# A change to a kernel

A Trainium2 kernel in raw Bass. Each change is traced through the code before it is run; then its result is given, and at the end why.

## The inputs

From the reference program:

~~~python
D_MODEL = 2048
BATCH = 1
SEQ = 256
DEPTH = 1
GDN_HEADS = 8
GDN_HEAD_DIM = 128
GDN_WIDTH = GDN_HEADS * GDN_HEAD_DIM
CONV_WIDTH = 4
GDN_CHUNK = 64
MOBA_HEADS = 8
MOBA_HEAD_DIM = 128
MOBA_WIDTH = MOBA_HEADS * MOBA_HEAD_DIM
MOBA_BLOCK = 256
MOBA_TOPK = 3
MOBA_QCHUNK = 128
NORM_EPS = 1e-6
NEG_INF = -1e30
SPLITS = (3 * GDN_WIDTH, GDN_WIDTH, GDN_HEADS, GDN_HEADS, 3 * MOBA_WIDTH, MOBA_WIDTH, D_MODEL, D_MODEL)
IN_WIDTH = 3 * GDN_WIDTH + GDN_WIDTH + 2 * GDN_HEADS + 3 * MOBA_WIDTH + MOBA_WIDTH + 2 * D_MODEL
D_MIX = D_MODEL
ROPE_THETA = 10000.0
RMS_EPS = 1e-6
NEG_INF_2 = -1e30
TINY = 1e-30
Q_BLOCK = 128
WIDTH_A = D_MIX // 2
HEAD_DIM_A = 128
N_HEADS_A = WIDTH_A // HEAD_DIM_A
N_KV_A = 2
GROUP_A = N_HEADS_A // N_KV_A
KV_A = N_KV_A * HEAD_DIM_A
CMP_BLOCK = 32
CMP_STRIDE = 16
CMP_HIDDEN = 256
SEL_BLOCK = 64
SEL_TOPK = 16
SEL_Q_CHUNK = 32
WIN_A = 512
FORCE_SCORE = 1e4
WIDTH_B = D_MIX - WIDTH_A
HEAD_DIM_B = 64
N_HEADS_B = WIDTH_B // HEAD_DIM_B
def setup_inputs(seed=0):
    out = dict(first_inputs(seed))
    for name, value in second_inputs(seed + 1).items():
        if name != "x":
            out[name + "_2"] = value
    return out
def setup_inputs(seed=0):
    import zlib
    import numpy as np
    out = dict(_drawn_inputs(seed))
    spreads = {}
    factors = {'cmp_k_w1_2': 3.62,
     'cmp_k_w2_2': 3.755,
     'cmp_k_pos_2': 8.0,
     'cmp_v_pos_2': 7.268,
     'sinks_2': 33.8,
     'norm_g_2': 8.0,
     'final_g_2': 32.793}
    for name, (base, spread) in spreads.items():
        noise = np.random.default_rng([zlib.crc32(name.encode()), seed]).standard_normal(out[name].shape)
        drawn = base * np.exp(spread * noise) if base else spread * noise
        out[name] = __import__('jax').numpy.asarray(drawn.astype(out[name].dtype))
    for name, factor in factors.items():
        out[name] = (out[name] * factor).astype(out[name].dtype)
    return out
~~~

## The kernel

This version passes the check below. Parts that the changes do not touch are left out, as marked.

~~~python
from contextlib import ExitStack
import numpy as np
import concourse.bass as bass
from concourse import mybir
F32 = mybir.dt.float32
F32R = mybir.dt.float32r
BF16 = mybir.dt.bfloat16
ALU = mybir.AluOpType
ACT = mybir.ActivationFunctionType
AXX = mybir.AxisListType.X
P = 128
SEQ = 256
# ... lines 13 to 17 left out
COLS = 512
# ... lines 19 to 37 left out
    def event(self, *key):
        self.n += self.step
        assert key not in self.seen, (self.name, key)
        self.seen[key] = self.n
        return self.sem, self.step
    def after(self, *key):
        if self.known is None:
            return self.sem, 1
        return self.sem, self.known[key]
class Group:
    def __init__(self, name, weight, col, lhs, kt=KT, cols=COLS, kind="proj"):
        self.name, self.weight, self.col, self.lhs, self.kt, self.cols, self.kind = name, weight, col, lhs, kt, cols, kind
def groups():
    z, mo = 3 * GDN_W, 4 * GDN_W + 2 * HEADS
    mz, ga = mo + 3 * 1024, mo + 4 * 1024
    gb = ga + D
    out = []
    for h in range(2):
        for n, part in enumerate("qkv"):
            out.append(Group(("conv", part, h), "w_in", n * GDN_W + h * COLS, "h1", kind="channels"))
    for h in range(2):
        out.append(Group(("z", h), "w_in", z + h * COLS, "h1"))
    for h in range(2):
        for n, part in enumerate("qkv"):
            out.append(Group(("moba", part, h), "w_in", mo + n * 1024 + h * COLS, "h1",
                             kind="proj" if part == "v" else "channels"))
    for h in range(2):
        out.append(Group(("mz", h), "w_in", mz + h * COLS, "h1"))
    def gates(c):
        out.append(Group(("ga", c), "w_in", ga + c * COLS, "h1"))
        out.append(Group(("gb", c), "w_in", gb + c * COLS, "h1"))
    def branches(c):
        out.append(Group(("ua", c), "w_branch_a", c * COLS, "oa", kt=8))
        out.append(Group(("ub", c), "w_branch_b", c * COLS, "ob", kt=8))
    gates(0)
    gates(1)
    branches(0)
    branches(1)
    gates(2)
    branches(2)
    gates(3)
    branches(3)
    for c in range(4):
        out.append(Group(("wo", c), "w_out", c * COLS, "merged"))
    out.append(Group(("kcv",), "w_in_2", 1024, "h2"))
    out.append(Group(("qa", 0), "w_in_2", 0, "h2"))
    out.append(Group(("ksv",), "w_in_2", 1536, "h2"))
    out.append(Group(("kwv",), "w_in_2", 2048, "h2"))
    out.append(Group(("kvb",), "w_in_2", 4632, "h2", cols=256))
    out.append(Group(("qb", 0), "w_in_2", 3608, "h2"))
    out.append(Group(("qa", 1), "w_in_2", 512, "h2"))
    out.append(Group(("cmp", "k"), "cmp_k_w1_2", 0, "blk", kt=CMP_L, cols=256, kind="cmp"))
    out.append(Group(("qb", 1), "w_in_2", 3608 + COLS, "h2"))
    out.append(Group(("cmp", "v"), "cmp_v_w1_2", 0, "blk", kt=CMP_L, cols=256, kind="cmp"))
    for h in range(2):
        out.append(Group(("za", h), "w_in_2", 2560 + h * COLS, "h2"))
    for h in range(2):
        out.append(Group(("zb", h), "w_in_2", 4888 + h * COLS, "h2"))
    for c in range(4):
        out.append(Group(("w2", c), "w_out_2", c * COLS, "y"))
    return out
GROUPS = groups()
PIECES = []
END = {}
for _g, _group in enumerate(GROUPS):
    _n = PIECE_KT * COLS // _group.cols
    _own = [(_g, _k, _n, _k == 0, _k + _n == _group.kt) for _k in range(0, _group.kt, _n)]
# ... lines 105 to 111 stand in the diff
    if _piece[4]:
        END[GROUPS[_piece[0]].name] = _no
TICKS = len(PIECES)
LAST = 40
def plan():
    steps = [[] for _ in range(TICKS + LAST)]
    def at(tick, *step):
        steps[tick].append(step)
    for n in (2, 3):
        at(n - 2, "scale_x", n)
        for t in range(NT):
            at(n - 2, "flip", "h1", n, t)
    for n in range(4):
        at(n + 1, "sq1", n)
    at(5, "norm1")
    at(6, "small_rows")
    at(6, "r1_row")
    at(12, "ba_split")
    at(20, "few_rows", "ba")
    at(21, "ba")
    at(22, "softplus")
    at(23, "gates")
    at(24, "gcum")
    at(25, "exp_gcum")
    at(26, "beta_gcum")
    for h in range(2):
        for part in "qkv":
            c = END[("conv", part, h)]
            at(c + 1, "raw_out", part, h)
            at(c + 2, "conv", part, h, 0)
            at(c + 3, "conv", part, h, 1)
            at(c + 4, "conv_silu", part, h)
            at(c + 5, "conv_back", part, h)
            at(c + 6, "token_out", part, h)
            if part != "v":
                at(c + 8, "qk_flip", part, h)
                at(c + 9, "qk_out", part, h)
    base = END[("conv", "v", 1)] + 8
    for h in range(2):
        for t in range(NT):
            s = base + 4 * t
            at(s, "gu", h, t)
            at(s + 1, "gram", h, t)
            at(s + 2, "decay", h, t)
            at(s + 3, "tri", h, t)
            at(s + 4, "tri_flip", h, t)
            at(s + 5, "invert_first", h, t)
            for n in range(2, LEVELS + 1):
                at(s + 8 + 3 * (n - 2), "invert_y", h, t, n)
                at(s + 9 + 3 * (n - 2), "invert_t", h, t, n)
                if n < LEVELS:
                    at(s + 10 + 3 * (n - 2), "invert_flip", h, t, n)
        s = base + 29
        for n in range(5):
            at(s + n, "delta", h, n)
        at(s + 5, "delta_norm", h)
        for t in range(NT):
            at(s + 7, "flip", "oa", h, t)
        base += 33
    base = s + 8
    for h in range(2):
        at(END[("z", h)] + 1, "z_out", h)
    for h in range(2):
        for part in "qk":
            at(END[("moba", part, h)] + 1, "m_out", part, h)
        at(END[("moba", "v", h)] + 1, "m_v", h)
        at(END[("mz", h)] + 1, "mz_out", h)
    s = max(base, END[("mz", 1)] + 2)
    for h in range(2):
        for t in range(NT):
            for n in range(5):
                at(s + n, "att", "m", h, t, n)
            at(s + 5, "flip", "ob", h, t)
            s += 4
    for c in range(4):
        at(END[("ga", c)] + 1, "gate_out", "a", c)
        at(END[("gb", c)] + 1, "gate_out", "b", c)
        at(END[("ua", c)] + 1, "branch", "a", c)
        at(END[("ub", c)] + 1, "branch", "b", c)
        for t in range(NT):
            at(END[("ub", c)] + 3, "flip", "merged", c, t)
        at(END[("wo", c)] + 1, "y_out", c)
    c = END[("wo", 3)]
    steps[c] += steps[c + 1]
    steps[c + 1] = []
    at(c, "residual", 0)
    at(c, "residual", 1)
    for n in range(4):
        for t in range(NT):
            at(c + n, "flip", "h2", n, t)
        if n in (1, 2):
            at(c + n, "residual", n + 1)
        at(c + 2 + n, "sq2", n)
    at(c + 5, "ag_split")
    at(c + 6, "norm2")
    at(c + 6, "few_rows", "ag")
    at(c + 7, "ag")
    at(c + 8, "head_gates")
# ... lines 210 to 216 stand in the diff
        at(END[("cmp", part)] + 1, "cmp_rows", part)
        at(END[("cmp", part)] + 2, "cmp_fold", part)
        at(END[("cmp", part)] + (6 if part == "k" else 4), "cmp_out", part)
    s = END[("ksv",)] + 5
    def attend(start, kind, h):
        for t in range(NT):
            for n in range(5):
                at(start + 4 * t + n, "att", kind, h, t, n)
        return start + 4 * NT
    s = attend(max(END[("ksv",)], END[("qa", 0)]) + 4, "s", 0)
    s = attend(max(s, END[("kwv",)] + 4), "w", 0)
    s = max(s, END[("kvb",)] + 4, END[("qb", 0)] + 4)
    s = attend(attend(s, "b", 0), "b", 1)
    s = max(s, END[("qa", 1)] + 4)
    s = attend(attend(s, "s", 1), "w", 1)
    s = max(s + 1, END[("cmp", "v")] + 5)
    for t in range(NT):
        for n in range(5):
            at(s + n, "catt", t, n)
        s += 5
    s = max(s, END[("qb", 1)] + 4)
    first = s
    s = attend(attend(s, "b", 2), "b", 3)
    for n, (name, h) in enumerate((("za", 0), ("za", 1), ("zb", 0), ("zb", 1))):
        c = END[(name, h)]
        at(c + 1, "z2_out", n)
        gate = max(c + 2, first + 1) if n < 2 else max(c + 2, first + 1 if n == 2 else s + 1)
        at(gate, "y_gate", n)
        turn = gate + 2
        while first <= turn < s and (turn - first) % 4 not in (1, 2):
            turn += 1
        for t in range(NT):
            at(turn, "flip", "y", n, t)
    for c in range(4):
        at(END[("w2", c)] + 1, "y2_out", c)
    at(END[("w2", 3)] + 2, "finish")
    return steps
PLAN = plan()
def constants():
    i, j = np.arange(P)[:, None], np.arange(P)[None, :]
    f = np.float32
    out = {"ident": (i == j).astype(f), "upto": (i <= j).astype(f)}
    level = []
    for n in range(1, LEVELS + 1):
        m = 2 ** (n - 1)
        level.append(((i // (2 * m) == j // (2 * m)) & (j // m % 2 == 1) & (i // m % 2 == 0)).astype(f))
    below = (i > j).astype(f)
    out["levels"] = np.ascontiguousarray(np.stack([below, level[0].T] + level, 1))
    causal = np.where(j <= i, 0.0, NEG).astype(f)
    out["masks"] = np.ascontiguousarray(np.concatenate(
        [np.zeros((P, P), f), causal, np.where(j > i, 0.0, NEG).astype(f), causal], 1))
    s = np.arange(SEQ)
    ok = (np.arange(N_CMP) * 16 + 31)[None, :] <= s[:, None]
    cm = np.stack([np.where(ok, 0.0, NEG), ok.astype(f)], 1).astype(f)
    out["cmask"] = np.ascontiguousarray(cm.reshape(NT, P, 2, N_CMP).transpose(1, 2, 0, 3))
    rope = []
    for d in (128, 64):
        inv = f(10000.0) ** (-np.arange(0, d, 2, dtype=f) / f(d))
        ang = (s.astype(f)[:, None] * inv[None, :].astype(f)).astype(f).astype(np.float64)
        cos, sin = np.cos(ang), np.sin(ang)
        both = np.stack([np.concatenate([cos, cos], 1), np.concatenate([-sin, sin], 1)], 0).astype(f)
        rope.append(both.reshape(2, NT, P, d).transpose(2, 0, 1, 3))
    out["rope_a"], out["rope_b"] = (np.ascontiguousarray(r) for r in rope)
    return out
def build(nc, known, ins, out):
    ctx = ExitStack()
    with ctx:
# ... lines 284 to 327 left out
        tot = bit(NT)
# ... lines 329 to 379 left out
        merged = arena("merged", [P, NT, COLS], F32, 96)
# ... lines 381 to 427 left out
        dve_did = signal("dve_did")
        pool_did = signal("pool_did")
        flip_source = signal("flip_source")
# ... lines 431 to 435 left out
        LHS = {"h1": (h_hi, h_lo), "h2": (h_hi, h_lo), "oa": (oa_hi, oa_lo), "ob": (ob_hi, ob_lo),
               "merged": (m_hi, m_lo), "y": (m_hi, m_lo)}
        def flip_bank(name, n, t):
            return {"oa": 3 * t, "ob": 3, "y": 2 + t}.get(name, (2 * n + t) % AUX)
        def acc_of(tick):
            return acc[:, PIECES[tick][0] % 2]
# ... lines 442 to 472 left out
        def piece_source(no):
            g, k0, n, _, _ = PIECES[no]
# ... lines 475 to 477 left out
        def piece_view(buf, no):
            g, _, n, _, _ = PIECES[no]
# ... lines 480 to 496 left out
                load(no)
            loads = [
                (rows_in[0:96, 0], ins["conv_w"][0].rearrange("j (i c) -> (j i) c", c=P)),
                (rows_in[0:CMP_L, 1], ins["cmp_k_pos_2"][0]),
                (rows_in[CMP_L:2 * CMP_L, 1], ins["cmp_v_pos_2"][0]),
                (ba_raw[:, :, 0:16], ins["w_in"][0][:, 4 * GDN_W:4 * GDN_W + 16].rearrange("(k p) c -> p k c", p=P)),
                (dt_row, ins["dt_bias"][0].partition_broadcast(P)),
                (alog_row, ins["a_log"][0].partition_broadcast(P)),
                (upto[:], ins["upto"]),
            ]
            for n, (to, source) in enumerate(loads):
                sp.dma_start(to, source).then_inc(*const_ready.event(n))
            loads = [
                (levels[:], ins["levels"]),
                (masks[:], ins["masks"].rearrange("p (a b) -> p a b", a=2)),
                (cmask[:], ins["cmask"]),
                (rope_a[:], ins["rope_a"]),
                (rope_b[:], ins["rope_b"]),
                (gnorm_w[:], ins["gdn_norm_w"][0].partition_broadcast(P)),
                (sink_row, ins["sinks_2"][0].partition_broadcast(P)),
                (w2s["k"][:], ins["cmp_k_w2_2"][0].rearrange("(k p) c -> p k c", p=P)),
                (w2s["v"][:], ins["cmp_v_w2_2"][0].rearrange("(k p) c -> p k c", p=P)),
            ]
            for n, (to, source) in enumerate(loads):
                sp.dma_start(to, source).then_inc(*block2_rows.event(n))
            for no in range(RAW_SLOTS, TICKS):
                load(no)
            store = out[0].rearrange("(t p) d -> p t d", p=P)
            for m in range(2):
                for t in range(NT):
                    cols = slice(m * D // 2, (m + 1) * D // 2)
                    sp.wait_ge(*(act_did, dve_did)[t].after("finish", m))
                    sp.dma_start(store[:, t, cols], y3[:, t, cols]).then_inc(*stored.event(m, t))
            sp.wait_ge(*stored.after(1, NT - 1))
        @block.gpsimd
        def _(pool):
            n_chain = [0]
            def link(ins_):
                n_chain[0] += 1
                ins_.then_inc(pool_chain, 1)
                pool.wait_ge(pool_chain, n_chain[0])
            link(pool.memset(half[:], -0.5))
            pool.memset(ones[:], 1.0).then_inc(*pool_did.event("ones"))
            def root(dst, src, scale, key, times=None):
                n = dst.shape[-1]
                link(pool.tensor_scalar(dst, src, scale, EPS, ALU.mult, ALU.add))
                last = pool.tensor_tensor(dst, dst, half[:, 0:n], ALU.pow)
                if times is not None:
                    link(last)
                    last = pool.tensor_scalar(dst, dst, times, None, ALU.mult)
                last.then_inc(*pool_did.event(*key))
            def norm1():
                pool.wait_ge(*dve_did.after("sum1"))
                root(r1, tot, 1.0 / D, ("r1",))
            def token_out(part, h):
                if part != "v":
                    pool.wait_ge(*dve_did.after("ssq", part, h))
                    root(rnorm, ssq, 1.0, ("rnorm", part, h), SCALE if part == "q" else None)
            def delta_norm(h):
                pool.wait_ge(*dve_did.after("delta_ssq", h))
                root(rnorm, ssq, 1.0 / P, ("delta_rnorm", h))
# ... lines 558 to 564 stand in the diff
                    for n in range(4):
                        for t in range(NT):
                            pool.wait_ge(*flip_filled.after("merged", n, t))
                    pool.dma_start(ba_raw[:], ins["w_in_2"][0][:, 3584:3608].rearrange("(k p) c -> p k c", p=P)).then_inc(
                        *ba_ready.event(0))
            def residual(n):
                if n == 0:
                    pool.wait_ge(*dve_did.after("sumy"))
                    root(ry, tot, 1.0 / D, ("ry",))
                if n == 3:
                    pool.wait_ge(*dve_did.after("x2", 3))
                    pool.dma_start(scratch.rearrange("(t p) d -> p t d", p=P), x2[:]).then_inc(*spilled.event(0))
            def norm2():
                pool.wait_ge(*dve_did.after("sum2"))
                root(r2, tot, 1.0 / D, ("r2",))
                pool.wait_ge(*flip_filled.after("h2", 3, 1))
                pool.memset(kz[:], 0.0).then_inc(*pool_did.event("kz"))
            def att(kind, h, t, n):
                if (kind, h, t, n) == ("w", 1, 1, 4):
                    pool.wait_ge(*dve_did.after("catt", 1))
                    pool.dma_start(x3[:], scratch.rearrange("(t p) d -> p t d", p=P)).then_inc(*x3_ready.event(0))
                if (kind, h, t, n) == ("b", 3, 1, 4):
                    pool.wait_ge(*pe_did.after("att", "b", 3, 1, 4))
                    pool.dma_start(last_row[:], ins["final_g_2"].partition_broadcast(P)).then_inc(*last_ready.event(0))
            def finish():
                pool.wait_ge(*dve_did.after("sum3"))
                root(r3, tot, 1.0 / D, ("r3",))
            steps = {"token_out": token_out, "delta_norm": delta_norm, "branch": branch,
                     "norm1": norm1, "norm2": norm2, "residual": residual, "att": att, "finish": finish}
            for tick in range(TICKS + LAST):
                for name, *args in PLAN[tick]:
                    if name in steps:
                        steps[name](*args)
        @block.scalar
        def _(act):
            n_chain = [0]
            def link(ins_):
                n_chain[0] += 1
                ins_.then_inc(act_chain, 1)
                act.wait_ge(act_chain, n_chain[0])
            def split(no):
                slot = no % SPLIT_SLOTS
                act.wait_ge(*raw_ready[no % RAW_SLOTS].after(no))
                if no >= SPLIT_SLOTS:
                    act.wait_ge(*used.after(no - SPLIT_SLOTS))
                n = PIECES[no][2] * GROUPS[PIECES[no][0]].cols
                act.activation(hi_w[slot][:, 0:n], raw_w[no % RAW_SLOTS][:, 0:n], ACT.Copy).then_inc(
                    *hi_ready.event(no))
            def scaled(dst, source, r, func, last):
                for t in range(NT):
                    i = act.activation(dst[:, t], source[:, t], func, scale=r[:, t:t + 1])
                i.then_inc(*last)
            def squares(sources, key):
                for m, (source, to) in enumerate(sources):
                    last = act.activation(junk[:], source, ACT.Square, accum_out=to)
                    if m < len(sources) - 1:
                        link(last)
                last.then_inc(*act_did.event(*key))
                act.wait_ge(*act_did.after(*key))
            def flip(name, n, t):
                b = flip_bank(name, n, t)
# ... lines 626 to 692 left out
            def tri_flip(h, t):
                act.wait_ge(*pe_did.after("tri_flip", h, t))
                act.activation(chain[t]["low_t"][:], aux[:, 3].rearrange("p (i c) -> p i c", c=P), ACT.Copy).then_inc(
                    *act_did.event("tri_flip", h, t))
            def invert_flip(h, t, n):
                if n <= BLOCK_LEVELS:
                    return
                act.wait_ge(*pe_did.after("invert_flip", h, t, n))
                act.activation(blocks_of(chain[t]["inv"], n, 0), half_bank(1, n), ACT.Copy).then_inc(
                    *act_did.event("invert_flip", h, t, n))
            def delta(h, n):
                bank_to = {0: (0, delta_u), 1: (1, delta_s), 3: (1, delta_u)}
                if n in bank_to:
                    b, to = bank_to[n]
                    act.wait_ge(*pe_did.after("delta", h, n))
                    act.activation(to[:], aux[:, b].rearrange("p (i c) -> p i c", c=P), ACT.Copy).then_inc(
                        *act_did.event("delta", h, n))
            def delta_norm(h):
                act.wait_ge(*dve_did.after("delta", h, 4))
                act.activation(delta_sq[:], k_tok[:, :, quad(h)], ACT.Square).then_inc(*act_did.event("delta_sq", h))
            def z_out(h):
                a = acc_of(END[("z", h)])
                act.wait_ge(*used.after(END[("z", h)]))
                if h == 0:
                    act.wait_ge(*dve_did.after("ssq", "k", 1))
                for t in range(NT):
                    i = act.activation(zs[:, t, quad(h)], a[:, t].rearrange("p (i c) -> p i c", c=P), ACT.Silu,
                                       scale=r1[:, t:t + 1])
                i.then_inc(*act_did.event("z", h))
            def m_v_(h):
                a = acc_of(END[("moba", "v", h)])
                act.wait_ge(*used.after(END[("moba", "v", h)]))
                for t in range(NT):
                    i = act.activation(m_v[:, t, quad(h)], a[:, t].rearrange("p (i c) -> p i c", c=P), ACT.Copy,
                                       scale=r1[:, t:t + 1])
                i.then_inc(*act_did.event("m_v", h))
            def mz_out(h):
                a = acc_of(END[("mz", h)])
                act.wait_ge(*used.after(END[("mz", h)]))
                for t in range(NT):
                    i = act.activation(mzs[:, t, quad(h)], a[:, t].rearrange("p (i c) -> p i c", c=P), ACT.Silu,
                                       scale=r1[:, t:t + 1])
                i.then_inc(*act_did.event("mz", h))
            def att(kind, h, t, n):
                k = (t + 1) * P
                if n == 2:
                    act.wait_ge(*dve_did.after("max", kind, h, t))
                    sc = SCALE_B if kind == "b" else SCALE
                    if kind == "b":
                        act.activation(esink[:, 0:QUAD], esink[:, 0:QUAD], ACT.Exp)
                    for i in range(QUAD):
                        e = act.activation(att_s[:, i * k:(i + 1) * k], att_s[:, i * k:(i + 1) * k], ACT.Exp,
                                           bias=nmx[:, i:i + 1], scale=sc, accum_out=den[:, i:i + 1])
                    e.then_inc(*act_did.event("exp", kind, h, t))
                if n == 3:
                    act.wait_ge(*pe_did.after("att", kind, h, t, 3))
                    if att_before[(kind, h, t)]:
                        act.wait_ge(*pe_did.after(*att_before[(kind, h, t)]))
                    act.activation(att_p[:, 0:t + 1], aux[:, 2:3 + t], ACT.Copy).then_inc(
                        *act_did.event("att_p", kind, h, t))
            def gate_out(ab, c):
# ... lines 754 to 760 stand in the diff
                act.wait_ge(*used.after(END[("wo", c)]))
                for t in range(NT):
                    if t:
                        act.wait_ge(*dve_did.after("y_out", c, t))
                    squares([(a[:, t], sumy[:, t * 4 + c:t * 4 + c + 1])], ("y_out", c, t))
            def sq2(n):
                act.wait_ge(*dve_did.after("x2", n))
                cols = slice(n * COLS, (n + 1) * COLS)
                squares([(x2[:, t, cols], sum2[:, t * 4 + n:t * 4 + n + 1]) for t in range(NT)], ("sq2", n))
            def ag_split():
                act.wait_ge(*ba_ready.after(0))
                act.activation(ag_parts[:, :, 0], ba_raw[:], ACT.Copy).then_inc(*act_did.event("ag_hi"))
            def head_gates():
                act.wait_ge(*pe_did.after("ag"))
                act.wait_ge(*pool_did.after("r2"))
                for t in range(NT):
                    i = act.activation(head_gate[:, t * 24:(t + 1) * 24], aux[:, 0, t * 24:(t + 1) * 24], ACT.Sigmoid,
                                       scale=r2[:, t:t + 1])
                i.then_inc(*act_did.event("head_gates"))
            def rope(*name):
                a = acc_of(END[name])
                half_ = COLS // 2
                to = {"kcv": rot[2][:, :, half_:COLS], "ksv": v2["vs"], "kwv": v2["vw"], "kvb": vb}.get(name[0])
                if to is None:
                    return
                act.wait_ge(*dve_did.after("rope_read", *name))
                act.wait_ge(*pool_did.after("kz"))
                w = P if name[0] == "kvb" else half_
                for t in range(NT):
                    s = a[:, t, w:2 * w]
                    if name[0] != "kcv":
                        s = s.rearrange("p (k c) -> p k c", k=2)
                    i = act.activation(to[:, t], s, ACT.Copy, scale=r2[:, t:t + 1])
                i.then_inc(*act_did.event("values", *name))
            def rope_flip(*name):
                act.wait_ge(*pe_did.after("rope_flip", *name))
                s = aux[:, 2:4].rearrange("p b (i c) -> p (b i) c", c=SEQ)
                if name[0] in ("qa", "qb"):
                    if name[0] == "qa":
                        to = qa_t[:, quad(name[1])]
                    else:
                        to = qb_t[name[1]][:]
                        act.wait_ge(*dve_did.after("blocks", "v"))
                        if name[1] == 1:
                            act.wait_ge(*used.after(END[("cmp", "v")]))
                    i = act.activation(to, s, ACT.Copy)
                elif name[0] == "kcv":
                    act.activation(kt2["kc"][:], s[:, 0:2], ACT.Copy)
                    i = act.activation(kt2["vc"][:], s[:, 2:4], ACT.Copy)
                elif name[0] == "kvb":
                    act.activation(kz[0:64, :, 0], s[0:64, 0:2], ACT.Copy)
                    i = act.activation(kz[64:P, :, 1], s[64:P, 0:2], ACT.Copy)
                else:
                    i = act.activation(kt2[name[0][0:2]][:], s[:, 0:2], ACT.Copy)
                i.then_inc(*act_did.event("rope_flip", *name))
            def blocks_split(part):
                act.wait_ge(*dve_did.after("blocks", part))
                act.activation(blk_parts[part][:, :, 0], blk[part][:].rearrange("p l i c -> p l (i c)"),
                               ACT.Copy).then_inc(*act_did.event("blocks_hi", part))
            def cmp_rows_(part):
                a = acc_of(END[("cmp", part)])
# ... lines 822 to 848 left out
            def z2_out(n):
# ... lines 850 to 852 left out
                if n == 0:
                    act.wait_ge(*pe_did.after("rope_flip", "qb", 1))
                if n >= 2:
                    act.wait_ge(*flip_source.after("y", n - 2))
# ... lines 857 to 871 left out
            steps = {"sq1": sq1, "few_rows": few_rows, "ba_split": ba_split, "softplus": softplus, "exp_gcum": exp_gcum, "sq2": sq2,
# ... lines 873 to 877 left out
                     "rope": rope, "rope_flip": rope_flip, "blocks_split": blocks_split, "cmp_rows": cmp_rows_,
# ... lines 879 to 887 left out
        def _(dve):
# ... lines 889 to 893 left out
            def split(no):
                slot = no % SPLIT_SLOTS
                dve.wait_ge(*hi_ready.after(no))
                n = PIECES[no][2] * GROUPS[PIECES[no][0]].cols
# ... lines 898 to 935 left out
            def scale_x(n):
                cols = slice(n * COLS, (n + 1) * COLS)
                for t in range(NT):
                    dve.wait_ge(*x_ready[n // 2 * 2 + t].after(0))
                    dve.tensor_tensor(xw[:, t, cols], x_in[:, t, cols], acc[:, n // 2, n % 2], ALU.mult).then_inc(
                        *flip_source.event("h1", n, t))
            def norm1():
                dve.wait_ge(*act_did.after("sq1", 3))
                dve.tensor_reduce(tot, tiles(sum1, 4), AXX, ALU.add).then_inc(*dve_did.event("sum1"))
# ... lines 945 to 961 left out
            def raw_out(part, h):
# ... lines 963 to 966 left out
                else:
                    dve.wait_ge(*dve_did.after("r1_row"))
                    dve.wait_ge(*act_did.after("sq1", 3))
                    dve.wait_ge(*flip_source.after("h1", 3, 1))
# ... lines 971 to 1092 left out
            def delta_norm(h):
# ... lines 1094 to 1104 left out
                last.then_inc(*flip_source.event("oa", h))
# ... lines 1106 to 1108 left out
                    z = zs[:, t, quad(h)]
                    last = dve.tensor_tensor(z, z, over_heads(gnorm_w[:]), ALU.mult)
                link(last)
            def att(kind, h, t, n):
                k = (t + 1) * P
                s = att_s[:, 0:QUAD * k].rearrange("p (i c) -> p i c", c=k)
                if n == 1:
                    dve.wait_ge(*pe_did.after("att", kind, h, t, 0))
                    if att_before[(kind, h, t)]:
                        dve.wait_ge(*pe_did.after(*att_before[(kind, h, t)][:-1], 3))
                    ps = aux[:, 0:2].rearrange("p b c -> p (b c)")[:, 0:QUAD * k].rearrange("p (i c) -> p i c", c=k)
                    mask = masks[:, 1 if kind == "b" else 0, SEQ - k:SEQ]
                    link(dve.tensor_tensor(s, ps, over_heads(mask), ALU.add))
                    link(dve.tensor_reduce(mx[:, 0:QUAD], s, AXX, ALU.max))
                    if kind == "b":
                        sinks = sink_row[:, quad(h)]
                        link(dve.scalar_tensor_tensor(mx[:, 0:QUAD], mx[:, 0:QUAD], SCALE_B, sinks, ALU.mult, ALU.max))
                        dve.tensor_tensor(esink[:, 0:QUAD], sinks, mx[:, 0:QUAD], ALU.subtract)
                    dve.tensor_scalar(nmx[:, 0:QUAD], mx[:, 0:QUAD], -1.0 if kind == "b" else -SCALE, None,
                                      ALU.mult).then_inc(*dve_did.event("max", kind, h, t))
                if n == 4:
                    dve.wait_ge(*act_did.after("exp", kind, h, t))
                    d, r = den[:, 0:QUAD], rden[:, 0:QUAD]
                    if kind == "b":
                        link(dve.tensor_tensor(d, d, esink[:, 0:QUAD], ALU.add))
                    link(dve.reciprocal(r, d))
                    if kind in "sw":
                        dve.wait_ge(*act_did.after("head_gates"))
                        o = t * 24 + h * QUAD * 3
                        gate = head_gate[:, o:o + QUAD * 3].rearrange("p (i b) -> p i b", b=3)[:, :, 1 if kind == "s" else 2]
                        link(dve.tensor_tensor(r, r, gate, ALU.mult))
                    dve.wait_ge(*pe_did.after("att", kind, h, t, 4))
                    w = 64 if kind == "b" else P
                    o = aux[:, 2, 0:QUAD * w].rearrange("p (i c) -> p i c", c=w)
                    if kind == "m":
                        to = att_o[:].rearrange("p (i c) -> p i c", c=P)
                        if att_before[(kind, h, t)]:
                            dve.wait_ge(*flip_filled.after("ob", *att_before[(kind, h, t)][2:4]))
                        link(dve.tensor_tensor(to, o, over_cols(r), ALU.mult))
                        dve.wait_ge(*act_did.after("mz", h))
                        dve.tensor_tensor(to, to, mzs[:, t, quad(h)], ALU.mult).then_inc(*flip_source.event("ob", h, t))
                        return
                    to = oa_tok if kind in "sw" else ob_tok
                    to = to[:, t, h * QUAD * w:(h + 1) * QUAD * w].rearrange("p (i c) -> p i c", c=w)
                    if kind == "w":
                        for i in range(QUAD):
                            last = dve.scalar_tensor_tensor(to[:, i], o[:, i], r[:, i:i + 1], to[:, i], ALU.mult, ALU.add)
                    else:
                        last = dve.tensor_tensor(to, o, over_cols(r, w), ALU.mult)
                    last.then_inc(*dve_did.event("att", kind, h, t))
            def branch(ab, c):
                a = acc_of(END[("u" + ab, c)])
                dve.wait_ge(*act_did.after("gate_out", ab, c))
                dve.wait_ge(*used.after(END[("u" + ab, c)]))
                to = sg[ab][c % 2]
                last = dve.tensor_tensor(to[:], to[:], a, ALU.mult)
                if ab == "a":
                    last.then_inc(*dve_did.event("branch", ab, c))
                    return
                last.then_inc(*dve_did.event("branch_mult", c))
                dve.wait_ge(*dve_did.after("branch_mult", c))
# ... lines 1170 to 1177 stand in the diff
                dve.wait_ge(*used.after(END[("wo", c)]))
                cols = slice(c * COLS, (c + 1) * COLS)
                for t in reversed(range(NT)):
                    if t == 0:
                        dve.wait_ge(*act_did.after("y_out", c, t))
                    dve.tensor_tensor(y1[:, t, cols], a[:, t], post_row[:, cols], ALU.mult).then_inc(
                        *dve_did.event("y_out", c, t))
            def residual(n):
                if n == 0:
                    dve.wait_ge(*act_did.after("y_out", 3, 1))
                    dve.tensor_reduce(tot, tiles(sumy, 4), AXX, ALU.add).then_inc(*dve_did.event("sumy"))
                    dve.wait_ge(*pool_did.after("ry"))
                    dve.wait_ge(*dve_did.after("y_out", 3, 0))
                cols = slice(n * COLS, (n + 1) * COLS)
                for t in range(NT):
                    last = dve.scalar_tensor_tensor(x2[:, t, cols], y1[:, t, cols], ry[:, t:t + 1], x2[:, t, cols],
                                                    ALU.mult, ALU.add)
                last.then_inc(*dve_did.event("x2", n))
                dve.wait_ge(*dve_did.after("x2", n))
                for t in range(NT):
                    dve.tensor_tensor(y1[:, t, cols], x2[:, t, cols], row2[:, cols], ALU.mult).then_inc(
                        *flip_source.event("h2", n, t))
            def norm2():
                dve.wait_ge(*act_did.after("sq2", 3))
                dve.tensor_reduce(tot, tiles(sum2, 4), AXX, ALU.add).then_inc(*dve_did.event("sum2"))
            def ag_split():
                dve.wait_ge(*act_did.after("ag_hi"))
                dve.tensor_tensor(ag_parts[:, :, 1], ba_raw[:], ag_parts[:, :, 0].bitcast(F32), ALU.subtract).then_inc(*dve_did.event("ag_lo"))
            def head_gates():
                dve.wait_ge(*pool_did.after("r2"))
                for t in range(NT):
                    for table in (rope_a, rope_b):
                        last = dve.tensor_scalar(table[:, :, t], table[:, :, t], r2[:, t:t + 1], None, ALU.mult)
                link(last)
            def rope(*name):
                a = acc_of(END[name])
                dve.wait_ge(*used.after(END[name]))
                table, d, heads = {"qa": (rope_a, 128, 4), "qb": (rope_b, 64, 8), "kvb": (rope_b, 64, 2)}.get(
                    name[0], (rope_a, 128, 2))
                w, d2 = heads * d, d // 2
                for t in range(NT):
                    x = a[:, t, 0:w].rearrange("p (i c) -> p i c", c=d)
                    ra, rb = (rot[i][:, t, 0:w].rearrange("p (i c) -> p i c", c=d) for i in range(2))
                    dve.tensor_tensor(ra, x, over_heads(table[:, 0, t], heads), ALU.mult)
                    dve.tensor_tensor(rb[:, :, 0:d2], x[:, :, d2:d], over_heads(table[:, 1, t, 0:d2], heads), ALU.mult)
                    last = dve.tensor_tensor(rb[:, :, d2:d], x[:, :, 0:d2], over_heads(table[:, 1, t, d2:d], heads),
                                             ALU.mult)
                last.then_inc(*dve_did.event("rope_read", *name))
                dve.wait_ge(*dve_did.after("rope_read", *name))
                if rope_before[name]:
                    dve.wait_ge(*pe_did.after("rope_flip", *rope_before[name]))
                for t in range(NT):
                    if name[0] == "kvb":
                        ra, rb = (rot[i][:, t, 0:w].rearrange("p (i c) -> p i c", c=d) for i in range(2))
                        rc = rot[2][:, t, 0:2 * w].rearrange("p (i r c) -> p i r c", r=2, c=d)
                        for r in range(2):
                            last = dve.tensor_tensor(rc[:, :, r], ra, rb, ALU.add)
                    else:
                        last = dve.tensor_tensor(rot[2][:, t, 0:w], rot[0][:, t, 0:w], rot[1][:, t, 0:w], ALU.add)
                last.then_inc(*dve_did.event("rope", *name))
            def blocks(part):
                if part == "k":
                    dve.wait_ge(*spilled.after(0))
                dve.wait_ge(*act_did.after("rope_flip", "kcv"))
# ... lines 1242 to 1279 left out
            def y_gate(n):
# ... lines 1281 to 1283 left out
                dve.tensor_tensor(tok, tok, z2[n % 2][:], ALU.mult).then_inc(*flip_source.event("y", n))
# ... lines 1285 to 1294 left out
            def finish():
                dve.wait_ge(*act_did.after("sq3", 3))
                dve.tensor_reduce(tot, tiles(sum3, 4), AXX, ALU.add).then_inc(*dve_did.event("sum3"))
# ... lines 1298 to 1308 left out
            steps = {"scale_x": scale_x, "norm1": norm1, "small_rows": small_rows, "ba_split": ba_split,
# ... lines 1310 to 1314 left out
                     "branch": branch, "y_out": y_out, "residual": residual, "head_gates": head_gates, "rope": rope,
# ... lines 1316 to 1323 left out
        def _(pe):
# ... lines 1325 to 1332 left out
            for c in range(4):
                acc_readers[("ga", c)] = (act_did, "gate_out", "a", c)
                acc_readers[("gb", c)] = (act_did, "gate_out", "b", c)
                acc_readers[("ua", c)] = (dve_did, "branch", "a", c)
# ... lines 1337 to 1339 left out
            for h in range(2):
# ... lines 1341 to 1347 left out
                for name in ("qa", "qb"):
                    acc_readers[(name, h)] = (dve_did, "rope", name, h)
            for name in ("kcv", "ksv", "kwv", "kvb"):
# ... lines 1351 to 1358 left out
            def products(no):
                g_, k0, n, first, last = PIECES[no]
# ... lines 1361 to 1363 left out
                elif first:
                    pe.wait_ge(*flip_source.after("h1", 2 * g_ + 1, 1))
# ... lines 1366 to 1406 left out
            def flip(name, n, t):
# ... lines 1408 to 1410 left out
                pe.wait_ge(*flip_source.after(name, *source))
# ... lines 1412 to 1417 left out
                elif name == "merged":
                    s = merged[:, t]
# ... lines 1420 to 1547 left out
            def att(kind, h, t, n):
                k = (t + 1) * P
                tok = slice(t * P, (t + 1) * P)
                if n == 0:
# ... lines 1552 to 1556 left out
                    elif kind == "b":
                        pe.wait_ge(*act_did.after("rope_flip", "kvb"))
                        pe.wait_ge(*act_did.after("rope_flip", "qb", h // 2))
                    else:
                        pe.wait_ge(*act_did.after("rope_flip", "qa", h))
                        pe.wait_ge(*act_did.after("rope_flip", "k" + kind + "v"))
# ... lines 1563 to 1580 left out
                elif n == 4:
                    take(2, (flip_source, "ob", h, t) if kind == "m" else (dve_did, "att", kind, h, t))
                    if kind == "m":
                        pe.wait_ge(*act_did.after("m_v", h))
                    else:
                        pe.wait_ge(*act_did.after("values", {"s": "ksv", "w": "kwv", "b": "kvb"}[kind]))
# ... lines 1587 to 1600 left out
            def rope_flip(*name):
                for b in (2, 3):
                    take(b, (act_did, "rope_flip", *name))
# ... lines 1604 to 1606 left out
                for i in range(2 if name[0] in ("ksv", "kwv", "kvb") else QUAD):
# ... lines 1608 to 1610 left out
                last.then_inc(*pe_did.event("rope_flip", *name))
# ... lines 1612 to 1677 left out
            steps = {"small_rows": small_rows, "few_rows": few_rows, "ba": ba_, "gcum": gcum_, "r1_row": r1_row_,
                     "conv_back": conv_back, "qk_flip": qk_flip, "invert_flip": invert_flip,
                     "gram": gram, "tri_flip": tri_flip, "invert_y": invert_y, "invert_t": invert_t, "delta": delta,
                     "att": att, "flip": flip, "ag": ag, "rope_flip": rope_flip,
# ... lines 1682 to 1706 left out
~~~

## The check

Each version is built for the chip and then run in the instruction-level simulator with its race detector on. The run must end, and the outputs must be finite and agree with the reference within bounds. A version can fail by a data race, a semaphore race, a deadlock, NaN or inf, wrong values, a read of memory that it has not written, or a refusal by the build. The simulator fills memory that was never written with NaN and refuses most reads of bytes that still belong to an earlier tile. The race detector takes semaphore waits and drains, with what follows from them, as order. Queue order serves between TensorE's matmuls and transposes, except in the row-tile case below; on another engine it does not order a compute instruction's write after an earlier compute instruction's read, whatever the distance. It also counts as data races, when nothing orders them, two engines on one PSUM bank and 32-partition quadrant, reads included; two matmuls from different row tiles of one tiling mode into one bank and quadrant; and two Pool instructions in which different Q7 cores both read or both write the same 16 partitions, the cores being counted from each operand's start partition. A wait on an engine's compute instruction covers its earlier compute instructions. Most reads of SBUF or PSUM bytes last written under another tensor's name are refused, padding included.

## Change 1, to the kernel above

~~~diff
--- before.py
+++ after.py
@@ -105,7 +105,7 @@
     if _group.kind == "cmp":
         _m = len(PIECES) - len(_own)
         for _i, _piece in enumerate(_own):
-            PIECES.insert(min(_m + 2 + 2 * _i, len(PIECES)), _piece)
+            PIECES.insert(min(_m + 3 + 2 * _i, len(PIECES)), _piece)
     else:
         PIECES += _own
 for _no, _piece in enumerate(PIECES):
@@ -210,7 +210,7 @@
     for name in (("kcv",), ("ksv",), ("kwv",), ("qa", 0), ("qa", 1), ("kvb",), ("qb", 0), ("qb", 1)):
         c = END[name]
         at(c + 1, "rope", *name)
-        at(c + 3, "rope_flip", *name)
+        at(c + (5 if name in (("kvb",), ("qa", 1), ("qb", 1)) else 3), "rope_flip", *name)
     for n, part in enumerate("kv"):
         at(END[("kcv",)] + 5 + n, "blocks", part)
         at(END[("kcv",)] + 6 + n, "blocks_split", part)
@@ -558,7 +558,7 @@
             def branch(ab, c):
                 if (ab, c) == ("b", 3):
                     pool.wait_ge(*used.after(END[("ub", 3)]))
-                    pool.wait_ge(*dve_did.after("branch", "b", 3))
+                    pool.wait_ge(*flip_source.after("merged", 3))
                     pool.dma_start(x2[:], ins["x"][0].rearrange("(t p) d -> p t d", p=P)).then_inc(*x_again.event(0))
                     pool.dma_start(post_row[:], ins["post_norm_w"][0].partition_broadcast(P)).then_inc(*x_again.event(1))
                     pool.dma_start(row2[:], ins["norm_g_2"][0].partition_broadcast(P)).then_inc(*x_again.event(2))
@@ -754,7 +754,7 @@
                 a = acc_of(END[("g" + ab, c)])
                 act.wait_ge(*used.after(END[("g" + ab, c)]))
                 if c >= 2:
-                    act.wait_ge(*dve_did.after("branch", "b", c - 2))
+                    act.wait_ge(*flip_source.after("merged", c - 2))
                 scaled(sg[ab][c % 2], a, r1, ACT.Sigmoid, act_did.event("gate_out", ab, c))
             def y_out(c):
                 a = acc_of(END[("wo", c)])
@@ -1170,8 +1170,6 @@
                 if c:
                     dve.wait_ge(*flip_filled.after("merged", c - 1, 1))
                 dve.tensor_tensor(merged[:], sg["a"][c % 2][:], to[:], ALU.add).then_inc(*flip_source.event("merged", c))
-                dve.wait_ge(*flip_source.after("merged", c))
-                dve.tensor_copy(tot[:, 0:1], tot[:, 0:1]).then_inc(*dve_did.event("branch", ab, c))
             def y_out(c):
                 a = acc_of(END[("wo", c)])
                 dve.wait_ge(*x_again.after(2))
~~~

### Trace

1. The diff, in order.
- `PIECES.insert`: each cmp piece not clamped to the end goes one place later, changing `END` of `qa1` and `qb1`, and the piece, split and acc order.
- `rope_flip` for `kvb`, `qa1`, `qb1` moves from c+3 to c+5 (aux banks 2 and 3, `rot[2]`).
- Pool `branch`: the wait before the x2 loads becomes `flip_source` merged 3.
- `gate_out`: the sg reuse wait becomes `flip_source` merged c-2.
- DVE `branch`: the self-wait on merged and the `tot` copy carrying `dve_did` branch b go.

2. Insert. `PIECE_KT` is not printed, so 4 is tried first. Previous group p0..p3 and cmp c0..c3, with `_m` at p0. Old: p0 p1 c0 p2 c1 p3 c2 c3. New: c0 at _m+3, c1 at _m+5, then clamped to the end: p0 p1 p2 c0 p3 c1 c2 c3. Order inside each group holds, none is lost, and the cmp end stays. `END` of the previous group falls by one. With 2, p7 moves from 13 to 12, the same shape.

3. Ticks from the start of kcv (size 4): ends are kcv 3, qa0 7, ksv 11, kwv 15, kvb 17, qb0 21, qa1 26, cmp k 29, qb1 34, cmp v 37. Acc parity: c0 of cmp k (tick 25) reuses qb0's half, read by rope at 22. qb1 starts at 30, after rope qa1 at 27. c0 of cmp v (tick 33) follows cmp_rows k at 30. Readers precede reuse.

4. Does attention on PE wait for a flip issued later? Starts: s0 15, w0 23, b0 31, b1 39, s1 47, w1 55, catt 64, b2 74. New flips: kvb 22, qa1 31, qb1 39, needed at 31, 47, 74. With pieces of 2: flips 40, 61, 77 against 47, 63, 90. Slack remains in both, so no cycle here.

5. Does rope stall? DVE rope qb0 at 22 waits on `pe_did` rope_flip kvb, now also tick 22. PE needs only rope kvb (18) and the readers of banks 2 and 3. Bank 2 was last read by DVE att at 19; the plan lists rope_flip before att n=3 of tick 22. Rope kvb at 18 already waits on the kwv flip at 18 in this same shape. Rope qb1 (35) follows flip qa1 (31).

6. `rot[0]` and `rot[1]` are written by rope qb0 before its wait on the flip. What orders those writes after the kvb adds that read them? Formerly the PE flip at 20 preceded `used` of tick 21; the flip at 22 no longer does. Between them, DVE att n=4 at tick 19 runs `link(dve.reciprocal(r, d))`, a wait on DVE's own later completion, which covers the adds. With pieces of 2, flip 40 precedes `used` 43.

7. Other users of the moved flips. Act's qb1 flip waits on `used` of cmp v, tick 37, before 39. `z2_out` 0 at 42 waits on flip qb1 at 39. The flips now share ticks with cmp_fold (31, 39) instead of cmp_rows; those bodies are left out. PE claims banks 2 and 3 through `take`, whose body is also unseen, but attention already interleaves there.

8. Wait swaps. Does merged c cover the sg reads? The add `dve.tensor_tensor(merged[:], sg["a"][c % 2][:], to[:], ALU.add)` itself increments `flip_source`, so its completion covers both reads and the earlier multiplications. Every printed `flip_source` increment is on DVE, hence one ordered count. Pool sees the same completion before overwriting x2, post_row and row2.

9. Removed self-wait. Later DVE writers: sg is rewritten by ScalarE behind `flip_source` merged c-2, and DVE then waits for `gate_out`. merged is rewritten after `flip_filled` merged c-1. y1 is written after `x_again`, which follows Pool's wait on merged 3. The `tot` copy changed no value; the next write is the sumy reduce, after `act_did` y_out 3,1. ScalarE passed `pool_did` r2-style ordering only later.

10. Correction to 9: the relevant old reader is Pool's r1 root. DVE's sumy reduce follows ScalarE work scaled by r1, whose order after r1 is in omitted lines; the former copy wrote `tot` earlier still, so the new write comes under more order.

11. Removed event `dve_did` branch b: printed users are the two replaced waits. The acc reader entry for ub is left out; `branch_mult` remains as an event after the acc read. No printed line asks for the lost key.

12. Forecast: pass. The riskiest access is rope qb0's write to `rot[0]` with the later kvb flip, closed by the att `link` between them; the residual doubt is in unseen cmp and acc-reader lines.

Verdict before the run: it passes the check (chance of passing: 80 in 100).

### Result

The version passed the check.

## Why change 1 passed

A near version deadlocked:

~~~text
DeadlockException: Deadlock detected!
simulate(): machine quiescent with 8 timeline(s) still parked — deadlock:
  Core 0: PE waits for ACT, ACT waits for PE.
  Core 0: PE is stuck at I-11626 (EventSemaphore, just before kernel.py:1331): act_did (Sem122) is 122 and must be >= 123. ACT I-2549 (Activation, kernel.py:806) would add 1, but ACT is stuck at it; 28 more instructions would add to it.
  Core 0: ACT is stuck at I-2549 (Activation, kernel.py:806): used (Sem120) is 331 and must be >= 332. PE I-11640 (Matmult, kernel.py:1377) would add 1, but comes 13 instructions after I-11626, where PE is stuck; 64 more instructions would add to it.
[cut]
~~~

From that version to this one:

~~~diff
--- before.py
+++ after.py
@@ -106,5 +106,5 @@
         _m = len(PIECES) - len(_own)
         for _i, _piece in enumerate(_own):
-            PIECES.insert(min(_m + 4 + 2 * _i, len(PIECES)), _piece)
+            PIECES.insert(min(_m + 3 + 2 * _i, len(PIECES)), _piece)
     else:
         PIECES += _own
@@ -211,5 +211,5 @@
         c = END[name]
         at(c + 1, "rope", *name)
-        at(c + 3, "rope_flip", *name)
+        at(c + (5 if name in (("kvb",), ("qa", 1), ("qb", 1)) else 3), "rope_flip", *name)
     for n, part in enumerate("kv"):
         at(END[("kcv",)] + 5 + n, "blocks", part)
@@ -559,5 +559,5 @@
                 if (ab, c) == ("b", 3):
                     pool.wait_ge(*used.after(END[("ub", 3)]))
-                    pool.wait_ge(*dve_did.after("branch", "b", 3))
+                    pool.wait_ge(*flip_source.after("merged", 3))
                     pool.dma_start(x2[:], ins["x"][0].rearrange("(t p) d -> p t d", p=P)).then_inc(*x_again.event(0))
                     pool.dma_start(post_row[:], ins["post_norm_w"][0].partition_broadcast(P)).then_inc(*x_again.event(1))
@@ -755,5 +755,5 @@
                 act.wait_ge(*used.after(END[("g" + ab, c)]))
                 if c >= 2:
-                    act.wait_ge(*dve_did.after("branch", "b", c - 2))
+                    act.wait_ge(*flip_source.after("merged", c - 2))
                 scaled(sg[ab][c % 2], a, r1, ACT.Sigmoid, act_did.event("gate_out", ab, c))
             def y_out(c):
@@ -1171,6 +1171,4 @@
                     dve.wait_ge(*flip_filled.after("merged", c - 1, 1))
                 dve.tensor_tensor(merged[:], sg["a"][c % 2][:], to[:], ALU.add).then_inc(*flip_source.event("merged", c))
-                dve.wait_ge(*flip_source.after("merged", c))
-                dve.tensor_copy(tot[:, 0:1], tot[:, 0:1]).then_inc(*dve_did.event("branch", ab, c))
             def y_out(c):
                 a = acc_of(END[("wo", c)])
~~~

The easiest break is `act.wait_ge(*used.after(END[("cmp", "v")]))` in ScalarE's `rope_flip` for `qb1`. PE fills aux banks 2 and 3 for that flip and cannot reuse them until ScalarE has copied them out, and ScalarE holds the copy until PE finishes cmp v. So PE must reach the last cmp v piece before it next needs those banks.

The near version's message puts `used` at 331 with 332 needed. The printed groups up to cmp v make 664/PIECE_KT pieces, so one `used` per piece gives PIECE_KT = 2. Counted from kcv's first piece, cmp v ends at tick 75.

With `_m + 4`, `END` of `qb1` is 71 and c + 3 puts the flip at 74. The last cmp v piece is still to come. PE then waits for `act_did` 123 ahead of matmul I-11640, and ScalarE at I-2549 waits for that matmul. The PE step is likely `att` of `w1` with n = 3, also at tick 74 and listed after the flip: ScalarE copies its result out of `aux[:, 2:3 + t]`, so it needs bank 2. The message does not name it, and that PE branch is not printed.

Here `_m + 3` gives `END` 72, and `c + (5 if name in ...)` gives flip 77, after tick 75. The rule is the code's own: the wait must be satisfiable from PE instructions queued ahead of the bank's next claim. `_m + 3` with c + 3 would give 75: not run.

On a chip. No chip run of this version is shown, and a pass in the simulator leaves that open.

The trace in hindsight. The forecast was right. Step 7 met the deciding wait, "Act's qb1 flip waits on `used` of cmp v, tick 37, before 39"; the true ticks are 75 and 77. It never followed PE's claim on the banks.

Step 3's "kcv 3, qa0 7, ksv 11, kwv 15, kvb 17, qb0 21, qa1 26, cmp k 29, qb1 34, cmp v 37" is false: 7, 15, 23, 31, 35, 43, 56, 59, 72, 75. Step 4's first set, "s0 15, w0 23, b0 31, b1 39, s1 47, w1 55, catt 64, b2 74", is false with it: 27, 35, 47, 55, 63, 71, 80, 90. Step 5's "now also tick 22" is false: rope qb0 is at 44, flip kvb at 40. So is its "Rope kvb at 18 already waits on the kwv flip at 18 in this same shape": rope kvb is at 36, the kwv flip at 34. Step 6's "no longer does" is false: flip 40 precedes `used` of tick 43, which orders the write by itself. The att `link` that step 12 credits also lies between, at ticks 39 and 43, but is not needed.

Step 4's second set, flips 40, 61, 77 against 47, 63, 90, recounts correctly. Step 7 left `take` unseen; the pass settles that doubt.

To carry over. When a change moves weight pieces or flips in a static plan, recompute, with the real piece size, the tick of each flip whose copy waits on a later `used`, and check that PE issues that piece before it claims the flip's banks again.
